# A change to a kernel

A Trainium2 kernel in raw Bass. Each change is traced through the code before it is run; then its result is given, and at the end why.

## The inputs

From the reference program:

~~~python
D_MODEL = 1024
BATCH = 1
SEQ = 256
DEPTH = 1
ATT_HEADS = 16
ATT_KV_HEADS = 2
ATT_HEAD_DIM = 64
WINDOW = 128
ROPE_DIM = ATT_HEAD_DIM // 4
ROPE_THETA = 500000.0
ML_HEADS = 8
ML_QK_DIM = 64
ML_V_DIM = 128
ML_CHUNK = 64
GATE_CAP = 15.0
PEER_HEADS = 8
PEER_KEY_DIM = 128
N_KEYS = 128
N_EXPERTS = N_KEYS * N_KEYS
PEER_TOPK = 16
PEER_TOKEN_BLOCK = 128
EPS = 1e-6
ATT_Q_W = ATT_HEADS * ATT_HEAD_DIM
ATT_KV_W = ATT_KV_HEADS * ATT_HEAD_DIM
ML_QK_W = ML_HEADS * ML_QK_DIM
ML_V_W = ML_HEADS * ML_V_DIM
IN_SPLITS = (ATT_Q_W, ATT_KV_W, ATT_KV_W, ML_QK_W, ML_QK_W, ML_V_W, ML_HEADS, ML_HEADS, ML_V_W, D_MODEL, D_MODEL)
IN_WIDTH = ATT_Q_W + 2 * ATT_KV_W + 2 * ML_QK_W + 2 * ML_V_W + 2 * ML_HEADS + 2 * D_MODEL
SB_HEADS = 8
SB_HEAD_DIM = 64
SB_WIDTH = SB_HEADS * SB_HEAD_DIM
Q_BLOCK = 128
HG_HEADS = 4
HG_KEY_DIM = 128
HG_VAL_DIM = 128
HG_KEY_WIDTH = HG_HEADS * HG_KEY_DIM
HG_WIDTH = HG_HEADS * HG_VAL_DIM
HG_CHUNK = 64
MIX_WIDTH = SB_WIDTH + HG_WIDTH
def setup_inputs(seed=0):
    out = dict(first_inputs(seed))
    for name, value in second_inputs(seed + 1).items():
        if name != "x":
            out[name + "_2"] = value
    return out
def setup_inputs(seed=0):
    import zlib
    import numpy as np
    out = dict(_drawn_inputs(seed))
    spreads = {}
    factors = {'ml_i_bias': 8.0,
     'q_norm_gain': 6.15,
     'k_norm_gain': 6.124,
     'attn_sinks': 28.399,
     'ml_out_norm_gain': 3.222,
     'norm1_g_2': 4.511,
     'q_norm_g_2': 25.824,
     'k_norm_g_2': 27.954,
     'lb_table_2': 3.214,
     'hg_norm_g_2': 8.0,
     'norm2_g_2': 13.508}
    for name, (base, spread) in spreads.items():
        noise = np.random.default_rng([zlib.crc32(name.encode()), seed]).standard_normal(out[name].shape)
        drawn = base * np.exp(spread * noise) if base else spread * noise
        out[name] = __import__('jax').numpy.asarray(drawn.astype(out[name].dtype))
    for name, factor in factors.items():
        out[name] = (out[name] * factor).astype(out[name].dtype)
    return out
~~~

## The kernel

This version passes the check below. Parts that the changes do not touch are left out, as marked.

~~~python
from contextlib import ExitStack
import numpy as np
import concourse.bass as bass
from concourse import mybir
F32 = mybir.dt.float32
R32 = mybir.dt.float32r
U32 = mybir.dt.uint32
I32 = mybir.dt.int32
ALU = mybir.AluOpType
ACT = mybir.ActivationFunctionType
AX = mybir.AxisListType.X
P = 128
S = 256
NB = S // P
D = 1024
KT = D // P
EPS = 1e-6
NEG = -1e30
AH, AKV, AD = 16, 2, 64
# ... lines 20 to 24 left out
PH, NKEY, TOPK = 8, 128, 16
# ... lines 26 to 43 left out
HGW = HH * HV
FF = -(-8 * D // (3 * 256)) * 256
W2N = 3 * SBW + 2 * HH * HK + 2 * HGW + 2 * D
CW = 512
# ... lines 48 to 53 stand in the diff
TWO_PI_PARTS = (6.28125, 0.0019352436065673828, 6.357301884918343e-08)
MAGIC = 12582912.0
# ... lines 56 to 58 left out
def build(nc, a, out):
    ctx = ExitStack()
    with ctx:
        def sb(name, shape, dt=F32):
            return ctx.enter_context(nc.sbuf_tensor(name, shape, dt))
        made = {}
        def sem(name):
            if name not in made:
                made[name] = ctx.enter_context(nc.semaphore(name))
            return made[name]
        NSMALL = 10
        with ExitStack() as shared:
            rows_w = shared.enter_context(nc.sbuf_tensor("rows_w", [P, 8, 2 * D], F32))
# ... lines 72 to 74 left out
        xres = sb("xres", [P, NB, D])
        with ExitStack() as shared:
            xn = shared.enter_context(nc.sbuf_tensor("xn", [P, NB, D], F32))
        hT_lo = sb("hT_lo", [P, KT, S], R32)
        hT_hi = sb("hT_hi", [P, KT, S], R32)
# ... lines 80 to 82 left out
        ps = ctx.enter_context(nc.psum_tensor("ps", [P, 8, 512], F32))
# ... lines 84 to 86 left out
            def take(self, *shape, dt=F32):
                n = int(np.prod(shape))
                v = (arena_r if dt == R32 else arena)[:, self.at:self.at + n]
                self.at += n
                assert self.at <= 23808, self.at
                if dt not in (F32, R32):
                    v = v.bitcast(dt)
                if len(shape) > 1:
                    names = "abcdef"[:len(shape)]
                    v = v.rearrange(f"p ({' '.join(names)}) -> p {' '.join(names)}",
                                    **{k: s for k, s in zip(names[1:], shape[1:])})
                return v
        ident = sb("ident", [P, P])
        ones = sb("ones", [P, P])
# ... lines 101 to 105 left out
        gcol = sb("gcol", [P, 4, KT])
# ... lines 107 to 109 left out
        ifbias = sb("ifbias", [P, 2, MH])
        pos_i = sb("pos_i", [P, NB], I32)
# ... lines 112 to 119 stand in the diff
        sgm = one.take(KT, S)
        mo = one.take(NB, MH * MV)
# ... lines 122 to 143 left out
        two = Area()
        h2 = two.take(NB, D)
# ... lines 146 to 155 left out
        bp = two.take(PR, TOPK, dt=U32)
        bij = two.take(2, PR * TOPK, dt=U32)
        bijf = two.take(2, PR * TOPK)
        exf = two.take(3, PR * TOPK)
# ... lines 160 to 165 stand in the diff
        wgt = sb("wgt", [P, 2, TOPK])
        diag = sb("diag", [P, 4, P])
        gsum = sb("gsum", [P, 2, PR])
        def at(first, *shape, dt=F32):
            return Area(first).take(*shape, dt=dt)
# ... lines 171 to 175 left out
        hv = at(11264, NB, HGW)
# ... lines 177 to 186 left out
        sg2 = [at(0, KT, S), at(8192, KT, S)]
        osbT_hi = at(3072, SBW // P, S, dt=R32)
        osbT_lo = at(16384, SBW // P, S, dt=R32)
        ohgT = at(20992, NB, HH, P)
        ohgT_hi = at(5120, HGW // P, S, dt=R32)
# ... lines 192 to 199 stand in the diff
        hidden = Area(3072 + 1024)
        hid_hi = hidden.take(4, 2, S, dt=R32)
        hid_lo = hidden.take(4, 2, S, dt=R32)
# ... lines 203 to 206 left out
        eps_col = sb("eps_col", [P, 1])
# ... lines 208 to 222 left out
        rows = sb("rows", [MH, 6, S])
        den = sb("den", [P, 4, NB, MH])
# ... lines 225 to 235 stand in the diff
        w1 = wview(a["w_in"])
        chunks = []
# ... lines 238 to 240 left out
        def add(name, view, done, n=2):
# ... lines 242 to 269 left out
        NPEER = len(chunks)
# ... lines 271 to 274 left out
        N2 = len(chunks)
# ... lines 276 to 278 left out
        NOUT = len(chunks)
# ... lines 280 to 282 left out
        NFFN = len(chunks)
        fg, fu = wview(a["w_ffn_gate_2"]), wview(a["w_ffn_up_2"])
        fd = wview(a["w_ffn_down_2"])
        NFF = FF // S
# ... lines 287 to 291 left out
        ffn_chunk = [n for n in range(NFFN, len(chunks)) if chunks[n][0] == "gate_up"]
        unit = {half: 2 * u for u, half in enumerate(halves)}
        ffn_halves = [half for half in halves if half[0] >= NFFN]
# ... lines 295 to 300 stand in the diff
            for g in range(len(views)):
                per_slot[n % SLOTS, g] = per_slot.get((n % SLOTS, g), 0) + 16
# ... lines 303 to 311 left out
        def upper_parts(act, n, g):
            act.wait_ge(slot_sem(n, g), loads[n, g])
            for u, t, cols in split_units(n, g):
                if u >= 4:
                    act.wait_ge(sem("unit_used"), u - 3)
                act.activation(w_hi[:, u // 2 % 2, t, 0:cols], raw_half(n, g)[:, t, 0:cols], ACT.Copy).then_inc(sem("hi_ready"), 1)
        def lower_parts(pool, n, g):
            for u, t, cols in split_units(n, g):
                pool.wait_ge(sem("hi_ready"), u + 1)
                pool.tensor_tensor(w_lo[:, u // 2 % 2, t, 0:cols], raw_half(n, g)[:, t, 0:cols], w_hi[:, u // 2 % 2, t, 0:cols].bitcast(F32),
                                   ALU.subtract).then_inc(sem("lo_ready"), 1)
# ... lines 323 to 332 left out
        def halves_of(first, last):
            return [(n, g) for n in range(first, last) for g in range(2)]
# ... lines 335 to 357 left out
        def _(sp):
            sp.dma_start(xres[:], a["x"].rearrange("(b p) n -> p b n", p=P)).then_inc(sem("x_loaded"), 16)
            sp.wait_ge(sem("x_loaded"), 16)
            sp.wait_ge(sem("small_loaded"), NSMALL * 16)
            for n, (nm, views) in enumerate(chunks):
                if n == NPEER:
                    sp.wait_ge(sem("x2_ready"), 4)
                    sp.dma_start(sk, a["sub_keys"]).then_inc(sem("sk_loaded"), 16)
                    sp.dma_start(n2row, a["n2row"]).then_inc(sem("sk_loaded"), 16)
                    sp.wait_ge(sem("row_free"), PICKS - TOPK + ARENA_ROWS + 4)
                for g, v in enumerate(views):
                    m = n - SLOTS
                    if m >= 0 and used[m] is not None:
                        if g == 0:
                            sp.wait_ge(sem(used[m][0]), used[m][1])
                    elif m >= 0:
                        for half in (range(g, g + 1) if used[n] is None else range(2)):
                            sp.wait_ge(sem("lo_ready"), unit[m, half] + 2)
                    if nm == "down":
                        to = raw_half(n, g).rearrange("p (r t) c -> p r (t c)", r=2)
                    elif nm in FLAT:
                        to = raw_half(n, g).rearrange("p t c -> p (t c)").rearrange("p (t c) -> p t c", c=CW)
                    elif used[n] is None:
                        to = raw_half(n, g)[:, :, 0:v.shape[2]]
# ... lines 382 to 390 stand in the diff
            def link(ins):
# ... lines 392 to 397 stand in the diff
            pool.memset(ones[:], 1.0)
            pool.memset(mask_band[:], 0.0)
# ... lines 400 to 410 left out
            for n, g in halves_of(0, NW1):
                lower_parts(pool, n, g)
            pool.iota(iota16[:], [[1, TOPK]], base=0, channel_multiplier=0, allow_small_or_imprecise_dtypes=True)
# ... lines 414 to 420 stand in the diff
            pool.affine_select(out=mask_str[:], in_=mask_str[:], compare_op=ALU.is_gt, fill=NEG, base=0,
                               pattern=[[1, P]], channel_multiplier=-1)
# ... lines 423 to 440 left out
            for g in range(NB * PH):
                if g % PR == 0:
                    pool.wait_ge(sem("routed"), g // PR + 1)
                for k in range(TOPK):
                    if g:
                        pool.wait_ge(sem("row_free"), (g - 1) * TOPK + k + 1)
                    elif k == ARENA_ROWS:
                        pool.wait_ge(sem("unit_used"), unit[NPEER - 1, 1] + 2)
                    j = g % PH * TOPK + k
                    pool.indirect_dma_start(pick_row(k, 0, 2 * D), None, a["peer_rows"],
                                            bass.IndirectOffsetOnAxis(ap=idx[:, g // PH, j:j + 1], axis=0)).then_inc(sem(f"row{k}"), 16)
# ... lines 452 to 463 stand in the diff
                act.activation(hT_hi[:, t, :], ps[:, t // 2, (t % 2) * S:(t % 2 + 1) * S], ACT.Copy,
# ... lines 465 to 474 stand in the diff
                dve.wait_ge(sem("sk_loaded"), 32)
                dve.wait_ge(sem("xn_ready"), 2 * NB)
                for b in range(NB):
                    ins = dve.tensor_tensor(h2[:, b, :], xn[:, b, :], n2row, ALU.mult)
                link(ins)
            dve.wait_ge(sem("turned"), KT // 2 * (k + 1))
            for t in range(KT):
                dve.wait_ge(sem("hT_hi_ready"), KT * k + t // 2 * 2 + 2)
                dve.scalar_tensor_tensor(out=hT_lo[:, t, :], in0=ps[:, t // 2, (t % 2) * S:(t % 2 + 1) * S], scalar=gcol[:, k, t:t + 1],
                                         in1=hT_hi[:, t, :].bitcast(F32), op0=ALU.mult, op1=ALU.subtract).then_inc(sem("hT_ready"), 1)
        def norm_pe(pe, k):
            for b in range(NB):
                pe.wait_ge(sem("xn_ready"), NB * k + b + 1)
                for t in range(KT):
                    ins = pe.transpose(ps[:, t // 2, (t % 2) * S + b * P:(t % 2) * S + (b + 1) * P],
                                       xn[:, b, t * P:(t + 1) * P], ident[:])
                    if b == NB - 1 and t % 2:
                        ins.then_inc(sem("turned"), 1)
        @block.tensor
        def _(pe):
            n_half = [0]
            def begin_half(evac, first):
                h = n_half[0]
                if h - first >= LB:
# ... lines 499 to 511 stand in the diff
                                to = bank[:, j * cols:(j + 1) * cols]
                                parts = ((x_hi[:, t, js], hi[:, t, 0:cols]), (x_hi[:, t, js], lo[:, t, 0:cols]), (x_lo[:, t, js], hi[:, t, 0:cols]))
                            else:
                                to = bank[:, j * S:(j + 1) * S]
                                parts = ((hi[:, t, js], x_hi[:, t, :]), (hi[:, t, js], x_lo[:, t, :]), (lo[:, t, js], x_hi[:, t, :]))
                            for e, (still, moving) in enumerate(parts):
                                ins = pe.matmul(to, still, moving, start=(t == 0 and j == 0 and e == 0), stop=(t == KT - 1 and e == 2),
                                                skip_group_check=True)
                    ins.then_inc(sem("unit_used"), 1)
            def half_whole(n, g, src, evac, done, first):
                if g == 0:
                    pe.wait_ge(slot_sem(n, 0), loads[n, 0])
                bank = begin_half(evac, first)
# ... lines 525 to 530 left out
            pe.wait_ge(sem("ident_ready"), 1)
            norm_pe(pe, 0)
            pe.wait_ge(sem("hT_ready"), KT)
# ... lines 534 to 591 left out
            def memory(h):
                if h >= 1:
# ... lines 594 to 597 left out
                    bank = ps[:, 6 + g % 2, :]
# ... lines 599 to 603 left out
                if h < MH:
# ... lines 605 to 609 left out
                    bank = ps[:, 4 + h % 2, :]
# ... lines 611 to 639 left out
            pe.wait_ge(sem("hT_ready"), 2 * KT)
# ... lines 641 to 652 left out
            for r, (n, g) in enumerate(halves_of(NQUERY, NPEER)):
                split_half(n, g, False, begin_half("q_evac", f))
                if r == 0:
                    pe.wait_ge(sem("sk_loaded"), 32)
# ... lines 657 to 662 stand in the diff
                for c in range(2):
                    ins = pe.matmul(acc[:, c, :], ident[:], xres[:, b, c * CW:(c + 1) * CW], start=True, stop=True)
                for p in range(b * PICKS // NB, (b + 1) * PICKS // NB):
                    pe.wait_ge(sem("diag_ready"), p + 1)
                    for c in range(2):
# ... lines 668 to 676 stand in the diff
                for j in range(8):
                    for b in range(NB):
                        ins = pe.transpose(ps[:, 4 + j // 2, (j % 2) * S + b * P:(j % 2) * S + (b + 1) * P],
                                           qk2[:, b, j * P:(j + 1) * P], ident[:])
# ... lines 681 to 715 left out
                    pe.wait_ge(sem("p2_evac"), 8)
# ... lines 717 to 733 left out
            def read(_):
                pe.wait_ge(sem("level_taken"), NLEV + 1)
                pe.wait_ge(sem("p2_evac"), 12)
# ... lines 737 to 745 left out
            def squares(_):
                pe.wait_ge(sem("osq_ready"), NB)
                for b in range(NB):
                    ins = pe.matmul(ps[:, 6 + b, :], ones[:], osq[:, b, :, :], start=True, stop=True)
                ins.then_inc(sem("osq_summed"), 1)
# ... lines 751 to 757 stand in the diff
            pe.wait_ge(sem("osb_split"), BATCHES)
            for v, (x_hi, x_lo) in enumerate(((osbT_hi, osbT_lo), (ohgT_hi, ohgT_lo))):
                if v:
                    pe.wait_ge(sem("ohg_ready"), 1)
                for g in range(2):
                    for u, _, _ in split_units(N2 + v, g):
                        pe.wait_ge(sem("lo_ready"), u + 1)
                        hi, lo = [w[:, u // 2 % 2].rearrange("p a c -> p (a c)").rearrange("p (t c) -> p t c", c=CW) for w in (w_hi, w_lo)]
                        for j in range(4):
                            to = ps[:, 4 * v + 2 * g + j // 2, (j % 2) * S:(j % 2 + 1) * S]
                            js = slice(j * P, (j + 1) * P)
                            for t in range(2 * (u % 2), 2 * (u % 2) + 2):
                                for e, (still, moving) in enumerate(((hi[:, t, js], x_hi[:, t, :]), (hi[:, t, js], x_lo[:, t, :]), (lo[:, t, js], x_hi[:, t, :]))):
                                    ins = pe.matmul(to, still, moving, start=(t == 0 and j % 2 == 0 and e == 0), stop=(t == KU - 1 and e == 2),
# ... lines 772 to 783 stand in the diff
                for u, _, _ in split_units(n, g):
                    j = u % 2
                    pe.wait_ge(sem("lo_ready"), u + 1)
                    hi, lo = [w[:, u // 2 % 2].rearrange("p (r t) c -> p r (t c)", r=2)[:, j, :] for w in (w_hi, w_lo)]
                    for b in range(NB):
                        for e in range(2):
                            h_hi, h_lo = hid_hi[:, c % 4, j, b * P:(b + 1) * P], hid_lo[:, c % 4, j, b * P:(b + 1) * P]
                            es = slice(e * CW, (e + 1) * CW)
# ... lines 792 to 803 stand in the diff
        @block.scalar
        def _(act):
            step = [0]
            def link(ins):
                step[0] += 1
                ins.then_inc(sem("act_step"), 1)
                act.wait_ge(sem("act_step"), step[0])
            for n, (t, v) in enumerate((("gcol", gcol[:]), ("mlgain", mlgain[:]), ("qkgain", qkgain[:]), ("sinks", sinks[:]),
# ... lines 812 to 817 stand in the diff
            def leave1(n, g):
                h = 2 * n + g
                nm = chunks[n][0]
                c = seen[:n].count(nm)
                act.wait_ge(sem("unit_used"), unit[n, g] + 2)
                bank = ps[:, h % LB, :]
# ... lines 824 to 910 left out
            for t in range(KT):
                act.wait_ge(sem("hm_turned"), t // 2 + 1)
                act.activation(hmT_hi[:, t, :], ps[:, 4 + t // 2, (t % 2) * S:(t % 2 + 1) * S], ACT.Copy,
                               scale=mlgain[:, t:t + 1]).then_inc(sem("hmT_hi_ready"), 1)
# ... lines 915 to 917 left out
            def leave_scores(r):
                act.wait_ge(sem("key_scores"), r + 1)
                h = r % NR * PR
                act.activation(scr[r // NR][:, h:h + PR, :, :].rearrange("p h q k -> p q h k"),
                               ps[:, 4 + 2 * (r % 2):6 + 2 * (r % 2), 0:PR * NKEY].rearrange("p q (h k) -> p q h k", h=PR),
                               ACT.Copy).then_inc(sem("scr_ready"), 1)
            for r, (n, g) in enumerate(halves_of(NQUERY, NPEER)):
                act.wait_ge(sem("unit_used"), unit[n, g] + 2)
                act.activation(qpT[:, PR * r:PR * (r + 1), :], ps[:, r % LB, :].rearrange("p (a b) -> p a b", a=PR),
                               ACT.Copy).then_inc(sem("q_evac"), 1)
# ... lines 928 to 932 left out
            def gate_exp(r):
                act.wait_ge(sem("best_shifted"), r + 1)
                x = gates[:, r * PR * TOPK:(r + 1) * PR * TOPK]
                act.activation(x, x, ACT.Exp).then_inc(sem("best_exp"), 1)
            def weights_of(g, k, n):
                o = g % 2
                act.wait_ge(sem("dot_done"), g * TOPK + k + n)
# ... lines 940 to 943 left out
                for i in range(k, k + n):
                    p = g * TOPK + i
# ... lines 946 to 955 stand in the diff
                    act.wait_ge(sem("gates_ready"), g // PR + 1)
                k = 0
                for n in gelu_steps(g):
# ... lines 959 to 971 stand in the diff
                h = 2 * c + g
                act.wait_ge(sem("unit_used"), unit[n, g] + 2)
                bank = ps[:, h % LB, :]
# ... lines 975 to 989 left out
                ins.then_inc(sem("p2_evac"), 1)
            def turn_sb(_):
                act.wait_ge(sem("sb_turned"), 1)
                for j in range(4):
                    ins = act.activation(qkT2[:, 2 * j:2 * j + 2, :], ps[:, 4 + j, :].rearrange("p (a b) -> p a b", a=2), ACT.Copy,
                                         scale=sbgain[:, j // 2:j // 2 + 1])
                ins.then_inc(sem("sbT_ready"), 1)
            def sb_root(_):
                act.wait_ge(sem("sb_ms"), 1)
                act.activation(hst2[:, 1, :, :], hst2[:, 0, :, :], ACT.Sqrt).then_inc(sem("sb_root"), 1)
# ... lines 1000 to 1006 stand in the diff
            def soft(k):
# ... lines 1008 to 1010 left out
                act.activation(e, e, ACT.Exp, scale=-1.0).then_inc(sem("soft_exp"), 1)
            def soft_ln(_):
                act.wait_ge(sem("soft_exp"), BATCHES)
                fz = "p k a b -> p (k a b)"
                act.activation(sp_.rearrange(fz), sp_.rearrange(fz), ACT.Ln, bias=1.0).then_inc(sem("sp_ln"), 1)
            def decay(k):
# ... lines 1017 to 1020 left out
                act.activation(x[:, :, 1, :], x[:, :, 1, :], ACT.Exp).then_inc(sem("diff_exp"), 1)
            def weights(k):
                act.wait_ge(sem("logw_ready"), k + 1)
                act.activation(zm[:, k, :, :], zm[:, k, :, :], ACT.Exp).then_inc(sem("w_ready"), 1)
            def osb(k):
                act.wait_ge(sem("osb_done"), k + 1)
                act.activation(osbT_hi[:, k, :], ps[:, 3, 0:S], ACT.Copy).then_inc(sem("osb_hi"), 1)
            def squares(_):
                act.wait_ge(sem("o_done"), 1)
                for b in range(NB):
                    act.activation(osq[:, b, :, :], ps[:, 4 + b, :].rearrange("p (a b) -> p a b", a=HH), ACT.Square).then_inc(sem("osq_ready"), 1)
            def hg_gate(_):
                act.wait_ge(sem("p2_evac"), 14)
# ... lines 1034 to 1040 stand in the diff
                act.activation(orr, orr, ACT.Exp, scale=-0.5).then_inc(sem("o_scaled"), 1)
            def gates2(_):
                act.wait_ge(sem("p2_evac"), len(halves2))
                for v in range(2):
                    act.activation(sg2[v], sg2[v], ACT.Sigmoid).then_inc(sem("g2_ready"), 1)
            def lb_exp(_):
                act.wait_ge(sem("lb_shifted"), 1)
                act.activation(lbs[:, 1:3, :], lbs[:, 1:3, :], ACT.Exp).then_inc(sem("lb_exp"), 1)
# ... lines 1049 to 1064 left out
            next2 = halves2 + halves_of(N2, N2 + 1)
            for i, (n, g) in enumerate(halves2):
                leave2(n, g)
# ... lines 1068 to 1086 stand in the diff
            def link(ins):
                step[0] += 1
                ins.then_inc(sem("dve_step"), 1)
                dve.wait_ge(sem("dve_step"), step[0])
# ... lines 1091 to 1106 left out
            NH = AH + AKV
            for b in range(NB):
                qk = p1[:, b, 0:NH * AD]
# ... lines 1110 to 1175 left out
            for j in range(4):
                bank = ps[:, 4 + j, :].rearrange("p (h b c) -> p h b c", h=2, b=2)
# ... lines 1178 to 1180 left out
            def mix(k):
# ... lines 1182 to 1184 left out
                    dve.wait_ge(sem("unit_used"), unit[NML, 0] + 2 * (k - 4) + 2)
                bank = ps[:, k % LB, :].rearrange("p (a b) -> p a b", a=2)
# ... lines 1187 to 1195 left out
            mixed = 0
# ... lines 1197 to 1231 left out
                dve.wait_ge(sem("unit_used"), unit[n, g] + 2)
# ... lines 1233 to 1312 left out
            for g in range(NB * PH):
# ... lines 1314 to 1316 left out
                for k in range(TOPK):
                    dve.wait_ge(sem(f"row{k}"), 16 * (g + 1))
                    row = pick_row(k, 0, D)
                    dve.tensor_tensor_reduce(row, row, h2[:, g // PH, :], 1.0, 0.0, ALU.mult, ALU.add,
# ... lines 1321 to 1327 stand in the diff
            dve.wait_ge(sem("lb_exp"), 1)
            link(dve.tensor_tensor(lbs[:, 3, :], lbs[:, 1, :], lbs[:, 2, :], ALU.add))
            link(dve.reciprocal(lbs[:, 4, :], lbs[:, 3, :]))
# ... lines 1331 to 1333 left out
            dve.wait_ge(sem("p2_evac"), 4)
# ... lines 1335 to 1338 left out
            dve.tensor_scalar(hst2[:, 0, :, :], hst2[:, 0, :, :], 1.0 / SD, EPS, ALU.mult, ALU.add).then_inc(sem("sb_ms"), 1)
# ... lines 1340 to 1346 left out
            dve.wait_ge(sem("p2_evac"), 6)
# ... lines 1348 to 1382 left out
            def take(k):
                dve.wait_ge(sem("level_done"), k + 1)
                if k == NLEV:
                    ins = dve.tensor_copy(ATx, ps[:, 6, :].rearrange("p (h t) -> p h t", h=HH))
                else:
                    m = ident[:] if k == 0 else lev_mask[:, k - 1, :]
                    for b in range(NB):
                        ins = dve.copy_predicated(AT[:, b, :, :], m.bitcast(U32).unsqueeze(1).broadcast_to([P, HH, P]),
                                                  ps[:, 6 + b, :].rearrange("p (h t) -> p h t", h=HH))
                ins.then_inc(sem("level_taken"), 1)
                dve.wait_ge(sem("level_taken"), k + 1)
# ... lines 1394 to 1403 left out
            dve.wait_ge(sem("p2_evac"), 8)
# ... lines 1405 to 1449 left out
            for v in range(2):
                dve.wait_ge(sem("g2_ready"), v + 1)
                for k in range(4):
                    if k % 2 == 0:
                        dve.wait_ge(sem("unit_used"), unit[N2 + v, k // 2] + 2)
# ... lines 1455 to 1484 stand in the diff
    col = lambda v: v.reshape(KT, P).T
    rep = lambda v: np.broadcast_to(v, (P,) + v.shape)
# ... lines 1487 to 1523 left out
~~~

## The check

Each version is built for the chip and then run in the instruction-level simulator with its race detector on. The run must end, and the outputs must be finite and agree with the reference within bounds. A version can fail by a data race, a semaphore race, a deadlock, NaN or inf, wrong values, a read of memory that it has not written, or a refusal by the build. The simulator fills memory that was never written with NaN and refuses most reads of bytes that still belong to an earlier tile. The race detector takes semaphore waits and drains, with what follows from them, as order. Queue order serves between TensorE's matmuls and transposes, except in the row-tile case below; on another engine it does not order a compute instruction's write after an earlier compute instruction's read, whatever the distance. It also counts as data races, when nothing orders them, two engines on one PSUM bank and 32-partition quadrant, reads included; two matmuls from different row tiles of one tiling mode into one bank and quadrant; and two Pool instructions in which different Q7 cores both read or both write the same 16 partitions, the cores being counted from each operand's start partition. A wait on an engine's compute instruction covers its earlier compute instructions. Most reads of SBUF or PSUM bytes last written under another tensor's name are refused, padding included.

## Change 1, to the kernel above

~~~diff
--- before.py
+++ after.py
@@ -48,6 +48,8 @@
 LB = 3
 PICKS = NB * PH * TOPK
 ARENA_ROWS = 7
+XN_ROW = 13
+LOG_EXP = "natural_log_exp_and_others"
 HALF = CW // 2
 SLOTS = 2
 KU = KT // 2
@@ -112,8 +114,8 @@
         freq = sb("freq", [P, RH])
         ss = sb("ss", [P, NB])
         ms = sb("ms", [P, NB])
-        sd = sb("sd", [P, NB])
         rr = sb("rr", [P, NB])
+        ssq = sb("ssq", [P, NB, 4])
         one = Area()
         p1 = one.take(NB, AH * AD + 2 * AKV * AD + 2 * MH)
         sga = one.take(KT, S)
@@ -160,6 +162,7 @@
         gates = two.take(NB * PH * TOPK)
         idx = two.take(NB, PH * TOPK, dt=U32)
         rows_a = two.take(ARENA_ROWS, 2 * D)
+        diag_r = two.take(NB, P)
         iota16 = sb("iota16", [P, TOPK])
         dots = sb("dots", [P, 2, TOPK])
         gelu = sb("gelu", [P, 2, TOPK])
@@ -192,8 +195,8 @@
         ohgT_lo = at(6144, HGW // P, S, dt=R32)
         osq = at(15360, NB, HH, P)
         orr = at(13312, NB, HH, P)
-        mixT2 = at(17408, KT, S)
-        tmp2 = at(22016, 2, S)
+        rbc = at(17408, S)
+        sqj = at(18432, NB, 4, S)
         mixT2_hi = at(10240, KT, S, dt=R32)
         mixT2_lo = at(12288, KT, S, dt=R32)
         silu = at(3072, 2, 2, S)
@@ -225,11 +228,11 @@
         def pick_row(k, first, n):
             if k < ARENA_ROWS:
                 return rows_a[:, k, first:first + n]
-            if k < ARENA_ROWS + 8:
-                return rows_w[:, k - ARENA_ROWS, first:first + n]
-            return xn[:].rearrange("p a b -> p (a b)")[:, first:first + n]
+            if k == XN_ROW:
+                return xn[:].rearrange("p a b -> p (a b)")[:, first:first + n]
+            return rows_w[:, RING_ROWS.index(k), first:first + n]
         def gelu_steps(g):
-            return (4, 4, 4, 4) if g < NB * PH - 1 else (4, 4, 4, 2, 1, 1)
+            return (4, 4, 4, 4) if g < NB * PH - 1 else (2, 2) + (1,) * 12
         block = ctx.enter_context(nc.Block())
         def wview(w):
             return w.rearrange("(t p) n -> p t n", p=P)
@@ -295,6 +298,8 @@
         down_half = [half for half in ffn_halves if chunks[half[0]][0] == "down"]
         ffn_unit = [unit[n, 0] for n in ffn_chunk]
         FLAT = ("down", "branch_sb", "branch_hg")
+        early = unit[NPEER, 0] // 2 % 2
+        RING_ROWS = (7, 8, 9, 10) + ((11, 14, 12, 15) if early == 0 else (14, 11, 15, 12))
         loads = {}
         per_slot = {}
         for n, (nm, views) in enumerate(chunks):
@@ -382,9 +387,12 @@
                     else:
                         to = ring[:, n % SLOTS, :, :]
                     sp.dma_start(to, v).then_inc(slot_sem(n, g), 16)
-            sp.wait_ge(sem("x5_ready"), 4)
-            sp.dma_start(out.rearrange("(b p) n -> p b n", p=P), xres[:]).then_inc(sem("stored"), 16)
-            sp.wait_ge(sem("stored"), 16)
+            for b in range(NB):
+                for e in range(2):
+                    es = slice(e * CW, (e + 1) * CW)
+                    sp.wait_ge(sem("x5_ready"), 2 * b + e + 1)
+                    sp.dma_start(out[b * P:(b + 1) * P, es], xres[:, b, es]).then_inc(sem("stored"), 16)
+            sp.wait_ge(sem("stored"), NB * 2 * 16)
         @block.gpsimd
         def _(pool):
             step = [0]
@@ -392,6 +400,7 @@
                 step[0] += 1
                 ins.then_inc(sem("pool_step"), 1)
                 pool.wait_ge(sem("pool_step"), step[0])
+            pool.memset(eps_col[:], EPS)
             link(pool.memset(ident[:], 0.0))
             pool.affine_select(out=ident[:], in_=ident[:], compare_op=ALU.not_equal, fill=1.0, base=0,
                                pattern=[[-1, P]], channel_multiplier=1).then_inc(sem("ident_ready"), 1)
@@ -414,7 +423,6 @@
             pool.memset(mask_str[:], 0.0)
             pool.memset(tri[:], 1.0)
             pool.memset(restart[:], 1.0)
-            pool.memset(eps_col[:], EPS)
             pool.wait_ge(sem("m_spread"), 1)
             pool.memset(restart64[:], 1.0)
             link(pool.memset(lev_mask[:], 0.0))
@@ -452,12 +460,15 @@
             for n, g in halves_of(NPEER, NFFN) + ffn_halves:
                 lower_parts(pool, n, g)
         def norm_act(act, k, ready, count, first):
-            if k != 2:
-                act.wait_ge(sem(ready), count)
-                for b in range(NB):
-                    act.activation(xn[:, b, :], xres[:, b, :], ACT.Square, accum_out=ss[:, b:b + 1]).then_inc(sem("sumsq"), 1)
-            act.wait_ge(sem("meansq"), k + 1)
-            act.activation(sd[:], ms[:], ACT.Sqrt).then_inc(sem("root"), 1)
+            act.preload_act_table_set(LOG_EXP)
+            act.wait_ge(sem(ready), count)
+            for b in range(NB):
+                ins = act.activation(xn[:, b, :], xres[:, b, :], ACT.Square, accum_out=ss[:, b:b + 1])
+            ins.then_inc(sem("sumsq"), 1)
+            act.wait_ge(sem("sumsq"), k + 1)
+            act.activation(ms[:], ss[:], ACT.Ln, scale=1.0 / D, bias=eps_col[:, 0:1]).then_inc(sem("log_ms"), 1)
+            act.wait_ge(sem("log_ms"), k + 1)
+            act.activation(rr[:], ms[:], ACT.Exp, scale=-0.5).then_inc(sem("root"), 1)
             upper_parts(act, first, 0)
             for t in range(KT):
                 act.wait_ge(sem("turned"), KT // 2 * k + t // 2 + 1)
@@ -465,10 +476,7 @@
                                scale=gcol[:, k, t:t + 1]).then_inc(sem("hT_hi_ready"), 1)
             upper_parts(act, first, 1)
         def norm_dve(dve, link, k):
-            dve.wait_ge(sem("sumsq"), NB * (k + 1))
-            dve.tensor_scalar(ms[:], ss[:], 1.0 / D, EPS, ALU.mult, ALU.add).then_inc(sem("meansq"), 1)
             dve.wait_ge(sem("root"), k + 1)
-            link(dve.reciprocal(rr[:], sd[:]))
             for b in range(NB):
                 dve.tensor_scalar(xn[:, b, :], xres[:, b, :], rr[:, b:b + 1], None, ALU.mult).then_inc(sem("xn_ready"), 1)
             if k == 1:
@@ -499,13 +507,15 @@
                     pe.wait_ge(sem(evac), h - first - LB + 1)
                 n_half[0] += 1
                 return ps[:, (h - first) % LB, :]
-            def split_half(n, g, tok, bank, x_hi=hT_hi, x_lo=hT_lo, mixed=None):
+            def split_half(n, g, tok, bank, x_hi=hT_hi, x_lo=hT_lo, mixed=None, fresh=None):
                 for u, ts, cols in split_units(n, g):
                     pe.wait_ge(sem("lo_ready"), u + 1)
                     if mixed:
                         pe.wait_ge(sem(mixed), ts.stop // 2)
                     hi, lo = w_hi[:, u // 2 % 2], w_lo[:, u // 2 % 2]
                     for t in range(ts.start, ts.stop):
+                        if fresh:
+                            pe.wait_ge(sem(fresh), t + 1)
                         for j in range(2):
                             js = slice(j * P, (j + 1) * P)
                             if tok:
@@ -657,6 +667,13 @@
                 key_scores(r)
             for r in range(NR, NB * NR):
                 key_scores(r)
+            def turn_scaled(b):
+                pe.wait_ge(sem("r3_ready"), b + 1)
+                for t in range(KT):
+                    ins = pe.matmul(ps[:, t // 2, (t % 2) * S + b * P:(t % 2) * S + (b + 1) * P],
+                                    xres[:, b, t * P:(t + 1) * P], diag_r[:, b, :], start=True, stop=True)
+                    if t % 2:
+                        ins.then_inc(sem("x3_turned"), 1)
             for b in range(NB):
                 pe.wait_ge(sem("scr_ready"), NB * NR)
                 acc = ps[:, 6 - 2 * b:8 - 2 * b, :]
@@ -668,9 +685,9 @@
                         ins = pe.matmul(acc[:, c, :], diag[:, p % 4, :], pick_row(p % TOPK, D + c * CW, CW),
                                         start=False, stop=True, skip_group_check=True)
                     ins.then_inc(sem("row_free"), 1)
-            pe.wait_ge(sem("x3_ready"), NB)
-            norm_pe(pe, 2)
-            pe.wait_ge(sem("hT_ready"), 3 * KT)
+                    if p == PICKS // NB + 3 * TOPK:
+                        turn_scaled(0)
+            turn_scaled(1)
             def turn_sb(_):
                 pe.wait_ge(sem("sb_normed"), 1)
                 pe.wait_ge(sem("masks2_ready"), 1)
@@ -751,7 +768,7 @@
             f = n_half[0]
             do = {"turn_sb": turn_sb, "z": z_scores, "rest": rest, "osb": osb, "level": level, "read": read, "squares": squares}
             for i, (n, g) in enumerate(halves2):
-                split_half(n, g, chunks[n][0] in ("qk", "v", "hv"), begin_half("p2_evac", f))
+                split_half(n, g, chunks[n][0] in ("qk", "v", "hv"), begin_half("p2_evac", f), fresh=None if i else "h3_ready")
                 for what, k in after2[i]:
                     do[what](k)
             pe.wait_ge(sem("p2_evac"), len(halves2))
@@ -772,12 +789,17 @@
                                                     skip_group_check=True)
                         ins.then_inc(sem("unit_used"), 1)
             f = n_half[0]
-            for n, g in halves_of(NOUT, NFFN):
+            def turn_sum(i):
+                pe.wait_ge(sem("x4_ready"), i + 1)
+                for t in (2 * i, 2 * i + 1):
+                    for b in range(NB):
+                        ins = pe.transpose(ps[:, 4 + i, (t % 2) * S + b * P:(t % 2) * S + (b + 1) * P], xres[:, b, t * P:(t + 1) * P], ident[:])
+                ins.then_inc(sem("x4_turned"), 1)
+            for i, (n, g) in enumerate(halves_of(NOUT, NFFN)):
                 split_half(n, g, True, begin_half("x4_ready", f), mixT2_hi, mixT2_lo, "mix2_ready")
-            pe.wait_ge(sem("x4_ready"), 4)
-            norm_pe(pe, 3)
-            pe.wait_ge(sem("hT_ready"), 4 * KT)
-            f = n_half[0]
+                if i:
+                    turn_sum(i - 1)
+            turn_sum(3)
             def down(c):
                 n, g = down_half[c]
                 pe.wait_ge(sem("hid_ready"), c + 1)
@@ -792,12 +814,20 @@
                             for m, (still, moving) in enumerate(((h_hi, hi[:, es]), (h_hi, lo[:, es]), (h_lo, hi[:, es]))):
                                 ins = pe.matmul(ps[:, 4 + 2 * b + e, :], still, moving, start=(c == 0 and j == 0 and m == 0),
                                                 stop=(c == NFF - 1 and j == 1 and m == 2), skip_group_check=True)
-                    ins.then_inc(sem("unit_used"), 1)
+                            if c == NFF - 1 and j == 1:
+                                ins.then_inc(sem("down_done"), 1)
+                    pe.sem_inc(sem("unit_used"), 1)
             for c, n in enumerate(ffn_chunk):
                 if c >= 2:
                     pe.wait_ge(sem("hid_ready"), c - 1)
                 for g in range(2):
-                    split_half(n, g, False, ps[:, (2 * c + g) % 4, :])
+                    split_half(n, g, False, ps[:, (2 * c + g) % 4, :], fresh=None if c or g else "h4_ready")
+                    if c == 0 and g == 0:
+                        pe.wait_ge(sem("r4_ready"), 1)
+                        pe.wait_ge(sem("h4_ready"), 2)
+                        for b in range(NB):
+                            ins = pe.matmul(ps[:, 4, b * P:(b + 1) * P], ones[:], diag_r[:, b, :], start=True, stop=True)
+                        ins.then_inc(sem("rbc_done"), 1)
                 if c % 2 or c == NFF - 1:
                     for e in range(c - c % 2, c + 1):
                         down(e)
@@ -812,6 +842,7 @@
                          ("ifbias", ifbias[:]), ("pos", pos_i[:]), ("freq", freq[:]), ("sbgain", sbgain[:]), ("hgain", hgain[:]), ("lbt", lbt[:]))):
                 act.dma_start(v, a[t]).then_inc(sem("small_loaded"), 16)
             act.wait_ge(sem("small_loaded"), NSMALL * 16)
+            act.wait_ge(sem("ident_ready"), 1)
             norm_act(act, 0, "x_loaded", 16, 0)
             act.wait_ge(sem("masks_ready"), 1)
             seen = [chunks[n][0] for n in range(N2)]
@@ -946,10 +977,19 @@
                     if p >= 4:
                         act.wait_ge(sem("row_free"), p - 3)
                     act.activation(diag[:, p % 4, :], ident[:], ACT.Copy, scale=wgt[:, o, i:i + 1]).then_inc(sem("diag_ready"), 1)
-            def leave_peer(b):
-                act.wait_ge(sem("row_free"), (b + 1) * PICKS // NB)
-                act.activation(xres[:, b, :], ps[:, 6 - 2 * b:8 - 2 * b, :].rearrange("p a b -> p (a b)"), ACT.Copy).then_inc(sem("x3_ready"), 1)
-                act.wait_ge(sem("x3_ready"), b + 1)
+            def leave_first(_):
+                act.wait_ge(sem("row_free"), PICKS // NB)
+                act.activation(xres[:, 0, :], ps[:, 6:8, :].rearrange("p a b -> p (a b)"), ACT.Copy).then_inc(sem("x3_left"), 1)
+                act.wait_ge(sem("x3_left"), 1)
+                act.activation(h2[:, 0, :], xres[:, 0, :], ACT.Square, accum_out=ssq[:, 0, 0:1]).then_inc(sem("x3_sq"), 1)
+                act.wait_ge(sem("x3_sq"), 1)
+                link(act.activation(ms[:, 0:1], ssq[:, 0, 0:1], ACT.Ln, scale=1.0 / D, bias=eps_col[:, 0:1]))
+                act.activation(rr[:, 0:1], ms[:, 0:1], ACT.Exp, scale=-0.5).then_inc(sem("r3"), 1)
+            def upper_x3(b, t):
+                act.wait_ge(sem("x3_turned"), 4 * b + t // 2 + 1)
+                bs = slice(b * P, (b + 1) * P)
+                act.activation(hT_hi[:, t, bs], ps[:, t // 2, (t % 2) * S + b * P:(t % 2) * S + (b + 1) * P], ACT.Copy,
+                               scale=gcol[:, 2, t:t + 1]).then_inc(sem("h3_hi"), 1)
             gate_exp(0)
             for g in range(NB * PH):
                 if g % PR == 0:
@@ -959,13 +999,25 @@
                     weights_of(g, k, n)
                     k += n
                     if g == PH and k == n:
-                        leave_peer(0)
+                        leave_first(0)
+                    if g == PH + 4 and k == n:
+                        for t in range(KT):
+                            upper_x3(0, t)
                 if g % PR == 0 and g // PR + 1 < NB * NR:
                     gate_exp(g // PR + 1)
-            act.activation(h2[:, 0, :], xres[:, 0, :], ACT.Square, accum_out=ss[:, 0:1]).then_inc(sem("sumsq"), 1)
-            leave_peer(1)
-            act.activation(h2[:, 1, :], xres[:, 1, :], ACT.Square, accum_out=ss[:, 1:2]).then_inc(sem("sumsq"), 1)
-            norm_act(act, 2, "x3_ready", NB, NPEER)
+            act.preload_act_table_set(LOG_EXP)
+            act.wait_ge(sem("row_free"), PICKS - TOPK + XN_ROW)
+            upper_parts(act, NPEER, 0)
+            act.wait_ge(sem("row_free"), PICKS)
+            act.activation(xres[:, 1, 0:CW], ps[:, 4, :], ACT.Copy).then_inc(sem("x3_left"), 1)
+            act.activation(h2[:, 1, 0:CW], ps[:, 4, :], ACT.Square, accum_out=ssq[:, 1, 0:1]).then_inc(sem("x3_sq"), 1)
+            act.wait_ge(sem("x3_sq"), 2)
+            act.wait_ge(sem("x3_sum"), 1)
+            link(act.activation(ms[:, 0:1], ssq[:, 1, 0:1], ACT.Ln, scale=1.0 / D, bias=ms[:, 1:2]))
+            act.activation(rr[:, 1:2], ms[:, 0:1], ACT.Exp, scale=-0.5).then_inc(sem("r3"), 1)
+            for t in range(KT):
+                upper_x3(1, t)
+            upper_parts(act, NPEER, 1)
             def leave2(n, g):
                 nm = chunks[n][0]
                 c = n - NPEER
@@ -1000,7 +1052,7 @@
             def log_f(_):
                 act.wait_ge(sem("lb_ready"), 1)
                 act.wait_ge(sem("key_ready"), 1)
-                act.preload_act_table_set("natural_log_exp_and_others")
+                act.preload_act_table_set(LOG_EXP)
                 for h in range(HH):
                     ins = act.activation(hf[:, h, :], hf[:, h, :], ACT.Ln, scale=lbs[:, 3, h:h + 1], bias=lbs[:, 0, h:h + 1])
                 ins.then_inc(sem("logf_ready"), 1)
@@ -1034,7 +1086,7 @@
                 act.activation(hg, hg, ACT.Silu).then_inc(sem("hg_ready"), 1)
             def o_scale(_):
                 act.wait_ge(sem("osq_summed"), 1)
-                act.preload_act_table_set("natural_log_exp_and_others")
+                act.preload_act_table_set(LOG_EXP)
                 for b in range(NB):
                     ins = act.activation(orr[:, b, :, :], ps[:, 6 + b, :].rearrange("p (a b) -> p a b", a=HH), ACT.Ln, scale=1.0 / HV, bias=eps_col[:, 0:1])
                 link(ins)
@@ -1068,19 +1120,58 @@
                 upper_parts(act, *next2[i + 2])
                 for part, k in act2[i]:
                     part(k)
-            for n, g in halves_of(N2 + 1, NFFN):
-                upper_parts(act, n, g)
-            norm_act(act, 3, "x4_ready", 4, NFFN)
+            def upper_mix(k):
+                act.wait_ge(sem("mix2_sum"), k + 1)
+                act.activation(mixT2_hi[:, 2 * k:2 * k + 2, :], ps[:, 4 + k, :].rearrange("p (a b) -> p a b", a=2), ACT.Copy).then_inc(sem("mix2_hi"), 1)
+            def upper_x4(i):
+                act.wait_ge(sem("x4_turned"), i + 1)
+                for t in (2 * i, 2 * i + 1):
+                    act.activation(hT_hi[:, t, :], ps[:, 4 + i, (t % 2) * S:(t % 2 + 1) * S], ACT.Copy, scale=gcol[:, 3, t:t + 1]).then_inc(sem("h4_hi"), 1)
+            def squares_x4(i):
+                act.wait_ge(sem("x4_ready"), i + 1)
+                for b in range(NB):
+                    act.activation(sqj[:, b, i, :], xres[:, b, i * HALF:(i + 1) * HALF], ACT.Square, accum_out=ssq[:, b, i:i + 1]).then_inc(sem("x4_sq"), 1)
+            upper_parts(act, N2 + 1, 0)
+            upper_parts(act, N2 + 1, 1)
+            upper_parts(act, NOUT, 0)
+            upper_mix(0)
+            upper_mix(1)
+            upper_parts(act, NOUT, 1)
+            upper_mix(2)
+            upper_mix(3)
+            act.preload_act_table_set(LOG_EXP)
+            upper_parts(act, NOUT + 1, 0)
+            upper_parts(act, NOUT + 1, 1)
+            upper_x4(0)
+            squares_x4(0)
+            upper_parts(act, NFFN, 0)
+            upper_x4(1)
+            squares_x4(1)
+            upper_x4(2)
+            upper_x4(3)
+            upper_parts(act, NFFN, 1)
+            squares_x4(2)
+            squares_x4(3)
+            act.wait_ge(sem("x4_sum"), 1)
+            link(act.activation(ms[:], ms[:], ACT.Ln, scale=1.0 / D, bias=eps_col[:, 0:1]))
+            act.activation(rr[:], ms[:], ACT.Exp, scale=-0.5).then_inc(sem("r4"), 1)
+            act.wait_ge(sem("rbc_done"), 1)
+            act.activation(rbc, ps[:, 4, 0:S], ACT.Copy).then_inc(sem("rbc_ready"), 1)
+            def hidden_hi(c):
+                act.wait_ge(sem("hid_sum"), c + 1)
+                if c >= 4:
+                    act.wait_ge(sem("unit_used"), unit[down_half[c - 4]] + 2)
+                act.activation(hid_hi[:, c % 4, :, :], ps[:, (2 * c + 1) % 4, :].rearrange("p (a b) -> p a b", a=2), ACT.Copy).then_inc(sem("hid_hi"), 1)
             c = 0
             for i, (n, g) in enumerate(ffn_halves):
-                if chunks[n][0] == "gate_up" and g == 0:
-                    act.wait_ge(sem("unit_used"), ffn_unit[c] + 2)
-                    if c >= 2:
-                        act.wait_ge(sem("hid_ready"), c - 1)
-                    act.activation(silu[:, c % 2, :, :], ps[:, (2 * c) % 4, :].rearrange("p (a b) -> p a b", a=2), ACT.Silu).then_inc(sem("silu_ready"), 1)
-                    c += 1
                 for half in ffn_halves[i + 2:i + 3]:
                     upper_parts(act, *half)
+                if chunks[n][0] == "gate_up" and g == 0:
+                    act.wait_ge(sem("gate_scaled"), c + 1)
+                    act.activation(silu[:, c % 2, :, :], silu[:, c % 2, :, :], ACT.Silu).then_inc(sem("silu_ready"), 1)
+                elif chunks[n][0] == "gate_up":
+                    hidden_hi(c)
+                    c += 1
         @block.vector
         def _(dve):
             step = [0]
@@ -1321,7 +1412,25 @@
                                              dots[:, o, k:k + 1]).then_inc(sem("dot_done"), 1)
                     if k % 4 == 3 and o == 0 and r + 1 < NB * NR:
                         route_part(r + 1, k // 4)
-            norm_dve(dve, link, 2)
+                if g == PH + 1:
+                    dve.wait_ge(sem("r3"), 1)
+                    dve.tensor_scalar(diag_r[:, 0, :], ident[:], rr[:, 0:1], None, ALU.mult).then_inc(sem("r3_ready"), 1)
+            def lower_x3(b, t):
+                dve.wait_ge(sem("h3_hi"), KT * b + t // 2 * 2 + 2)
+                bs = slice(b * P, (b + 1) * P)
+                return dve.scalar_tensor_tensor(out=hT_lo[:, t, bs], in0=ps[:, t // 2, (t % 2) * S + b * P:(t % 2) * S + (b + 1) * P],
+                                                scalar=gcol[:, 2, t:t + 1], in1=hT_hi[:, t, bs].bitcast(F32), op0=ALU.mult, op1=ALU.subtract)
+            dve.wait_ge(sem("row_free"), PICKS - TOPK + XN_ROW + 1)
+            for t in range(KT):
+                lower_x3(0, t)
+            dve.wait_ge(sem("row_free"), PICKS)
+            link(dve.tensor_copy(xres[:, 1, CW:D], ps[:, 5, :]))
+            link(dve.tensor_tensor_reduce(h2[:, 1, CW:D], xres[:, 1, CW:D], xres[:, 1, CW:D], 1.0, 0.0, ALU.mult, ALU.add, ssq[:, 1, 1:2]))
+            dve.tensor_scalar(ms[:, 1:2], ssq[:, 1, 1:2], 1.0 / D, EPS, ALU.mult, ALU.add).then_inc(sem("x3_sum"), 1)
+            dve.wait_ge(sem("r3"), 2)
+            dve.tensor_scalar(diag_r[:, 1, :], ident[:], rr[:, 1:2], None, ALU.mult).then_inc(sem("r3_ready"), 1)
+            for t in range(KT):
+                lower_x3(1, t).then_inc(sem("h3_ready"), 1)
             link(dve.tensor_tensor(lbs[:, 0, :], lbt[:, 0, :], lbt[:, 1, :], ALU.max))
             dve.tensor_tensor(lbs[:, 1:3, :], lbt[:], lbs[:, 0:1, :].broadcast_to([P, 2, HH]), ALU.subtract).then_inc(sem("lb_shifted"), 1)
             dve.memset(AT, 0.0)
@@ -1455,30 +1564,51 @@
                     t = slice(2 * k, 2 * k + 2)
                     bank = ps[:, 4 * v + k, :].rearrange("p (a b) -> p a b", a=2)
                     if v == 0:
-                        link(dve.tensor_tensor(mixT2[:, t, :], bank, sg2[0][:, t, :], ALU.mult))
+                        link(dve.tensor_tensor(bank, bank, sg2[0][:, t, :], ALU.mult))
                     else:
-                        link(dve.tensor_tensor(tmp2, bank, sg2[1][:, t, :], ALU.mult))
-                        link(dve.tensor_tensor(mixT2[:, t, :], mixT2[:, t, :], tmp2, ALU.add))
-                        link(dve.tensor_copy(mixT2_hi[:, t, :], mixT2[:, t, :]))
-                        dve.tensor_tensor(mixT2_lo[:, t, :], mixT2[:, t, :], mixT2_hi[:, t, :].bitcast(F32), ALU.subtract).then_inc(sem("mix2_ready"), 1)
-                        dve.wait_ge(sem("mix2_ready"), k + 1)
+                        link(dve.tensor_tensor(sg2[1][:, t, :], bank, sg2[1][:, t, :], ALU.mult))
+                        dve.tensor_tensor(bank, ps[:, k, :].rearrange("p (a b) -> p a b", a=2), sg2[1][:, t, :], ALU.add).then_inc(sem("mix2_sum"), 1)
+                        if k % 2:
+                            for i in (k - 1, k):
+                                dve.wait_ge(sem("mix2_hi"), i + 1)
+                                ti_ = slice(2 * i, 2 * i + 2)
+                                dve.tensor_tensor(mixT2_lo[:, ti_, :], ps[:, 4 + i, :].rearrange("p (a b) -> p a b", a=2),
+                                                  mixT2_hi[:, ti_, :].bitcast(F32), ALU.subtract).then_inc(sem("mix2_ready"), 1)
+            def lower_x4(i):
+                for t in (2 * i, 2 * i + 1):
+                    dve.wait_ge(sem("h4_hi"), 2 * i + 2)
+                    dve.scalar_tensor_tensor(out=hT_lo[:, t, :], in0=ps[:, 4 + i, (t % 2) * S:(t % 2 + 1) * S], scalar=gcol[:, 3, t:t + 1],
+                                             in1=hT_hi[:, t, :].bitcast(F32), op0=ALU.mult, op1=ALU.subtract).then_inc(sem("h4_ready"), 1)
             for i, (n, g) in enumerate(halves_of(NOUT, NFFN)):
                 add_half(i, n, g, "x4_ready")
-            norm_dve(dve, link, 3)
+                if 1 <= i <= 2:
+                    lower_x4(i - 1)
+            lower_x4(2)
+            lower_x4(3)
+            dve.wait_ge(sem("x4_sq"), 4 * NB)
+            dve.tensor_reduce(ms[:], ssq[:], AX, ALU.add).then_inc(sem("x4_sum"), 1)
+            dve.wait_ge(sem("r4"), 1)
+            for b in range(NB):
+                ins = dve.tensor_scalar(diag_r[:, b, :], ident[:], rr[:, b:b + 1], None, ALU.mult)
+            ins.then_inc(sem("r4_ready"), 1)
+            dve.wait_ge(sem("rbc_ready"), 1)
             for c in range(NFF):
+                dve.wait_ge(sem("unit_used"), ffn_unit[c] + 2)
+                x = silu[:, c % 2, :, :]
+                up = ps[:, (2 * c + 1) % 4, :].rearrange("p (a b) -> p a b", a=2)
+                dve.tensor_tensor(x, ps[:, (2 * c) % 4, :].rearrange("p (a b) -> p a b", a=2), rbc.unsqueeze(1).broadcast_to([P, 2, S]),
+                                  ALU.mult).then_inc(sem("gate_scaled"), 1)
                 dve.wait_ge(sem("unit_used"), ffn_unit[c] + 4)
                 dve.wait_ge(sem("silu_ready"), c + 1)
-                if c >= 4:
-                    dve.wait_ge(sem("unit_used"), unit[down_half[c - 4]] + 2)
-                x = silu[:, c % 2, :, :]
-                link(dve.tensor_tensor(x, x, ps[:, (2 * c + 1) % 4, :].rearrange("p (a b) -> p a b", a=2), ALU.mult))
-                link(dve.tensor_copy(hid_hi[:, c % 4, :, :], x))
-                dve.tensor_tensor(hid_lo[:, c % 4, :, :], x, hid_hi[:, c % 4, :, :].bitcast(F32), ALU.subtract).then_inc(sem("hid_ready"), 1)
-            dve.wait_ge(sem("unit_used"), unit[down_half[NFF - 1]] + 2)
+                dve.tensor_tensor(up, x, up, ALU.mult).then_inc(sem("hid_sum"), 1)
+                dve.wait_ge(sem("hid_hi"), c + 1)
+                dve.tensor_tensor(hid_lo[:, c % 4, :, :], up, hid_hi[:, c % 4, :, :].bitcast(F32), ALU.subtract).then_inc(sem("hid_ready"), 1)
             for b in range(NB):
-                for c in range(2):
-                    dve.tensor_tensor(xres[:, b, c * CW:(c + 1) * CW], xres[:, b, c * CW:(c + 1) * CW],
-                                      ps[:, 4 + 2 * b + c, :], ALU.add).then_inc(sem("x5_ready"), 1)
+                for e in range(2):
+                    es = slice(e * CW, (e + 1) * CW)
+                    dve.wait_ge(sem("down_done"), 2 * b + e + 1)
+                    dve.scalar_tensor_tensor(out=xres[:, b, es], in0=ps[:, 4 + 2 * b + e, :], scalar=rr[:, b:b + 1], in1=xres[:, b, es],
+                                             op0=ALU.mult, op1=ALU.add).then_inc(sem("x5_ready"), 1)
 def lay_out(inp):
     c = np.ascontiguousarray
     f = lambda k: np.asarray(inp[k])
~~~

### Trace

1. Diff in order.
   - Constants, `ssq`, `diag_r` (256 words), `rbc`, `sqj`; `sd`, `mixT2` and `tmp2` go.
   - `pick_row` is remapped, `gelu_steps` gets a new last group, `RING_ROWS` is added.
   - The output store becomes four pieces on `x5_ready`/`stored`.
   - The `eps_col` memset moves to the front of the Pool queue.
   - `norm_act`/`norm_dve` use Ln and Exp and serve only k=0,1.
   - `split_half` gains `fresh`.
   - `turn_scaled` (banks 0-3, `r3_ready`, `x3_turned`) replaces norm 2. `h3_hi` and `h3_ready` are new.
   - `turn_sum` (banks 4-7), `x4_sq` and `r4` replace norm 3. `rbc` comes through bank 4.
   - `down` uses `down_done` and `pe.sem_inc`.
   - The FFN gate is scaled by `rbc`; the residual add is scaled by `rr`.
   - The mix sum stays in PSUM (`mix2_sum`, `mix2_hi`).

2. `eps_col`: is it written before Ln reads it? The Pool memset precedes the ident instructions. ACT waits `ident_ready` ≥ 1 before `norm_act(0)`, and that wait covers Pool's earlier instructions. Ordered.

3. Norm 0 and 1: `sumsq` rises once per call, after the b=1 Square. The waits are k+1, then `log_ms`, then `root`. DVE's write of `xn` follows `root`, which covers ACT's Square junk there. Ordered.

4. Row map: k 0..6 use the arena, 7..10 use rows_w 0..3, 13 uses `xn`, and 11, 14, 12, 15 use rows_w 4..7 when `early` is 0. That is 16 distinct rows.
   - SP's wait is 256-16+7+4 = 251, which frees k up to 10.
   - ACT's wait is 253, which frees 11 and 12. On the apparent ring/hi/lo layout (left out) these are the early hi and lo slots.
   - The other slots follow `row_free` 256. If `early` is 1 the swapped tuple gives the same result.
   - `gelu_steps` for the last group sums to 2+2+12 = 16.

5. `leave_first`: runs at g=8 after four weights, with `row_free` ≥ 128. It reads banks 6 and 7 while PE accumulates b=1 in banks 4 and 5. The Square overwrites `h2[:, 0, :]`, whose dots for g<8 are finished, since PE consumed their diagonals. DVE waits `r3` 1 at g=9; PE turns at p = 128+48 = 176. ACT's g=12 wait, `x3_turned` ≥ 4, is met by work of group 11. No cycle.

6. `turn_scaled(0)` writes columns b=0 of banks 0-3. ACT reads them at g=12. DVE reads them in `lower_x3(0,t)` after `row_free` 254, each after `h3_hi` ≥ 2, 4, 6, 8. `turn_scaled(1)` writes the same banks, but waits `r3_ready` ≥ 2, which DVE raises after all `lower_x3(0,t)`. That closes the first reuse.

7. Tail of b=1: ACT reads bank 4 and DVE reads bank 5, so there is no shared bank. `ms[:, 1:2]` holds the second half's mean plus EPS and is the Ln bias after `x3_sum`. `ms[:, 0:1]` is rewritten after the earlier Exp read, ordered through `r3` 1, `r3_ready`, `x3_turned`. Values are right.

8. Who still reads banks 0-3 when the first projection half starts? DVE's last loop is `for t in range(KT): lower_x3(1, t).then_inc(sem("h3_ready"), 1)`.
   - t=0 reads bank 0 columns 128..255. t=1 reads bank 0 columns 384..511, since `t // 2` is 0 and (1%2)*256+128 = 384.
   - Counts: after t=0 `h3_ready` is 1; after t=1 it is 2; after t=7 it is 8.

9. PE side: the removed lines held `pe.wait_ge(sem("hT_ready"), 3 * KT)`, which covered every PSUM read of that norm. Now `f = n_half[0]` and the first call is `begin_half("p2_evac", f)` with h-first = 0. This waits for nothing (0 < LB = 3) and returns bank 0. `split_half` then waits `lo_ready` for the unit and `h3_ready` ≥ t+1, which is 1 for t=0.
   - The t=0, j=0 matmul writes bank 0 from column 0, with start set. j=1 writes from `cols`, 256 by `HALF`, so columns 256..511, which contain t=1's source.

10. Does another wait order this write after `lower_x3(1,1)`?
    - `lo_ready` comes from Pool, which depends on ACT's `hi_ready` and on loads, not on DVE's subtraction.
    - `turn_scaled(1)` waited `r3_ready` 2, raised before the loop.
    - `h3_ready` ≥ 1 covers only t=0.
    - The left-out lines up to the `f = n_half[0]` line appear to hold the bodies of the deferred functions.

    So PE's write and DVE's read of bank 0 on all quadrants are unordered. The PSUM page of the Trainium skill says a TensorE write against a VectorE read of one bank and quadrant is a collision whatever the columns; here the bytes overlap too. ACT's bank 0 reads are done, as `lower_x3(1,0)` waited `h3_hi` ≥ 10.

11. Middle and last trips: at t=2 PE still writes bank 0 while DVE reads bank 1, which is disjoint. The second half writes bank 1 after `h3_ready` 8, so it is ordered. The fault is confined to t=0 against t=1, and arises every run.

12. `mixT2`: ACT copies bank 4+k after `mix2_sum`; DVE's lo pass waits `mix2_hi`. `turn_sum(0)` writes bank 4 after `x4_ready` 1, which is later in DVE order. Ordered.

13. Does `h4_ready` share the fault of step 9? Transposes lie in banks 4-7 and the first gate half in bank 0. Its last reader, `add_half(3)`, is covered by `x4_ready` ≥ 4 in `turn_sum(3)`. `rbc` writes bank 4 after `h4_ready` 2, and both bank 4 readers are done. This one closes.

14. FFN: `rr` is left off the up branch and applied once in the final add, so the algebra holds. The up bank passes DVE, ACT, DVE through `hid_sum` and `hid_hi`; PE reuses it after `hid_ready` c-1.

15. `pe.sem_inc(sem("unit_used"), 1)` in `down` stands apart from the matmul. The skill's PSUM page warns that an increment on a sequencer instruction is not a completion signal. ACT overwrites `w_hi` on that count, so this is a second possible race. It depends on how the builder treats `sem_inc`, and comes later.

16. Ranking: the bank 0 overlap of steps 8-10 comes first, with no printed line closing it. The `sem_inc` question is later and less certain. The forecast is a data race between the first TensorE matmul of the `NPEER` half and the VectorE read in `lower_x3(1, 1)`.

Verdict before the run: it fails with a data race (chance of passing: 5 in 100).

### Result

The version failed with a data race.

~~~text
PsumBankConflict: PSUM bank conflict (core 0): PE WRITE(ps) and the earlier DVE READ(ps) both use PSUM bank 0, partitions 0-31, and nothing orders them: the earlier instruction is DVE instruction #1111 and engine PE is only synchronized with DVE instructions through #1110.
Prior Instruction I-11775 : DVE TensorScalarPtr wait:S[h3_hi]>=10 out=[dt.float32r@hT_lo_set+384:[[2048, 128], [1, 128]]] in=[dt.float32@ps_set+384:[[4096, 128], [1, 128]], dt.float32@gcol_set+17:[[32, 128], [1, 1]], dt.float32@hT_hi_set+384:[[2048, 128], [1, 128]]] op0=AluOpType.mult reverse0=False op1=AluOpType.subtract reverse1=False apply_transpose=False is_tensor_scalar_addr=False is_scalar_tensor_tensor=True is_tensor_tensor_scan=False negate_second_output=False  update:S[h3_ready]++1
Current Instruction I-4901 :  PE Matmult wait:S[h3_ready]>=1 out=[dt.float32@ps_set:[[4096, 128], [1, 256]]] in=[dt.float32r@w_hi_set:[[4096, 128], [1, 256]], dt.float32r@hT_hi_set:[[2048, 128], [1, 128]]] start_tensor_calc=True stop_tensor_calc=False tile_size=(128, 128) tile_position=(0, 0) 
~~~

## Trying a fix

Steps 8 to 10 found it. DVE #1111 is `lower_x3(1, 1)`, reading bank 0 from column 384; the PE matmul's `h3_ready` >= 1 covers only #1110. Both reads of a bank must be counted. Step 15's sequencer increment also leaves `unit_used` short of covering matmul reads.

~~~diff
--- before.py
+++ after.py
@@ -516,5 +516,5 @@
                     for t in range(ts.start, ts.stop):
                         if fresh:
-                            pe.wait_ge(sem(fresh), t + 1)
+                            pe.wait_ge(sem(fresh), t // 2 * 2 + 2)
                         for j in range(2):
                             js = slice(j * P, (j + 1) * P)
@@ -817,5 +817,6 @@
                             if c == NFF - 1 and j == 1:
                                 ins.then_inc(sem("down_done"), 1)
-                    pe.sem_inc(sem("unit_used"), 1)
+                    if c < NFF - 1 or j == 0:
+                        ins.then_inc(sem("unit_used"), 1)
             for c, n in enumerate(ffn_chunk):
                 if c >= 2:
~~~

The first matmul now waits for `h3_ready` 2, so both reads of bank 0 are over; the largest count stays 8, which both loops reach. In `down` the completion of the last matmul raises `unit_used`; only the final unit, which no printed wait needs, omits it. The left-out unit order and a fault in the untested later FFN and arena parts remain risks. Chance of passing: 74 in 100.

The patched version passed the check.

The run confirms that no reported fault remains; the patched version was not run on a chip. The patch cures the fault: both bank 0 reads precede the first write. At t=2, 4 and 6 it also waits for one tile more than is needed. In the `h4_ready` use this holds at t=0 as well, since `lower_x4` reads banks 4 to 7 and the gate half writes bank 0. The `down` hunk was not tested alone, so "leaves `unit_used` short of covering matmul reads" is supported for the chip but not shown by a run.

## Why change 1 failed

The deciding rule is in the message and in the PSUM page of the Trainium skill: a TensorE write and a VectorE read of one bank and quadrant must be ordered. Before the change, `pe.wait_ge(sem("hT_ready"), 3 * KT)` covered every read. That page measured `PSUM_COLLISION` and wrong reads on trn2. The j=1 matmul also overwrites the columns read, so on a chip `hT_lo` can get wrong values when the two overlap (not run).

The trace in hindsight. The forecast was right, and steps 8 to 10 decided it. Step 4 rested on a left-out ring and hi/lo layout, and step 10 on left-out lines before `f = n_half[0]`; the message settles the latter. Step 15's doubt about `pe.sem_inc(sem("unit_used"), 1)` stays open for the checker: the patched version attaches the increment with `ins.then_inc`, and no run kept the old form with the bank 0 fault mended. The PSUM page's warning about sequencer increments supports the doubt for a chip.

To carry over. When one wait for a whole PSUM evacuation is split into per-tile waits, map each tile to its bank: the first write into a bank must wait for every tile still read from that bank in the quadrants that it writes, not only for the tile whose data it consumes.
